# A change to a kernel

A Trainium2 kernel in Tile for eight cores. Each change is traced through the code before it is run; then its result is given, and at the end why.

## The inputs

From the reference program:

~~~python
D_MODEL = 1024
BATCH = 1
SEQ = 512
DEPTH = 2
N_MIXERS = 2
N_SSD = (DEPTH + 1) // 2
N_GMLP = DEPTH // 2
SSD_EXPAND = 2
SSD_INNER = SSD_EXPAND * D_MODEL
SSD_HEADDIM = 64
SSD_HEADS = SSD_INNER // SSD_HEADDIM
SSD_GROUPS = 8
SSD_STATE = 128
SSD_CONV_DIM = SSD_INNER + 2 * SSD_GROUPS * SSD_STATE
SSD_IN_DIM = 2 * SSD_INNER + 2 * SSD_GROUPS * SSD_STATE + SSD_HEADS
CONV_K = 4
CHUNK = 128
DT_MIN = 0.001
DT_MAX = 0.1
GMLP_INNER = 2 * D_MODEL
GMLP_GROUPS = 16
GMLP_GROUP_DIM = GMLP_INNER // GMLP_GROUPS
GMLP_CHUNK = 128
FFN_DIM = int(math.ceil((8 * D_MODEL / 3) / 256) * 256)
PLE_DIM = 256
RMS_EPS = 1e-6
LN_EPS = 1e-5
kernel_name = 'hybrid_ssd_gmlp_trunk'
_first_inputs = setup_float32
_narrow_inputs = setup_float32
~~~

The reference program's inputs, by name, type and shape, before any split over the cores:

~~~text
x: bfloat16 [1, 512, 1024]
p: bfloat16 [2, 1, 512, 256]
norm_mix: bfloat16 [2, 1024]
norm_ffn: bfloat16 [2, 1024]
ssd_w_in: bfloat16 [1, 1024, 6176]
ssd_conv_w: bfloat16 [1, 4, 4096]
ssd_conv_b: bfloat16 [1, 4096]
ssd_dt_bias: bfloat16 [1, 32]
ssd_a_log: bfloat16 [1, 32]
ssd_d: bfloat16 [1, 32]
ssd_norm_w: bfloat16 [1, 2048]
ssd_w_out: bfloat16 [1, 2048, 1024]
gmlp_w_in: bfloat16 [1, 1024, 4096]
gmlp_b_in: bfloat16 [1, 4096]
gmlp_ln_w: bfloat16 [1, 2048]
gmlp_ln_b: bfloat16 [1, 2048]
gmlp_w_s: bfloat16 [1, 16, 128, 128]
gmlp_b_s: bfloat16 [1, 16, 128]
gmlp_w_out: bfloat16 [1, 2048, 1024]
ffn_w_gate: bfloat16 [2, 1024, 2816]
ffn_w_up: bfloat16 [2, 1024, 2816]
ffn_w_down: bfloat16 [2, 2816, 1024]
ple_w_proj: bfloat16 [2, 256, 1024]
ple_norm: bfloat16 [2, 1024]
ple_gate_norm: bfloat16 [2, 1024]
ple_w_gate: bfloat16 [2, 1024, 1024]
final_norm: bfloat16 [1024]
~~~

## The kernel

This version passes the check below. Parts that the changes do not touch are left out, as marked.

~~~python
from concourse import mybir
import concourse.bass as bass
BF = mybir.dt.bfloat16
HF = mybir.dt.float16
F32 = mybir.dt.float32
ALU = mybir.AluOpType
ACT = mybir.ActivationFunctionType
AX = mybir.AxisListType
G = [list(range(8))]
W8 = ("core_a", "core_b", "hbm")
NP = 2
BUFS = {"esq": 1, "ew": 1, "ot": 1, "rws": 1, "sqx": 1, "rwf": 1, "sg": 3}
ROW_TILES = ("esq", "ew", "rws", "rwf", "a2s", "nsq", "nhw", "nrs", "hns")
SSD_TILES = ("sqx", "rh", "dtv", "dtn", "cbm", "wm", "xd", "xe", "bt", "sd", "g", "y1", "gs", "gss", "gn")
HOP = 0.12
class Steps:
    def __init__(self):
        self.free = {"PE": 0.3, "DVE": 0.3, "ACT": 0.3, "POOL": 1.3, "DMA": 1.2}
        self.writes, self.live, self.done = {}, [], {}
        self.end, self.cols, self.ticks, self.log = 0.0, {}, {}, []
    def pe_rate(self, t):
        k = int(t / 3.413)
        if self.cols.get(k - 1, 0) < 3060:
            return 1200.0
        return 2400.0 if self.cols.get(k - 2, 0) < 3060 else 1950.0
    def span(self, ap):
        dims = ap.ap
        width = dims[0][0] or 1
        lo = ap.offset % width if isinstance(ap.offset, int) else 0
        return lo, lo + sum((n - 1) * st for st, n in dims[1:]) + 1
    def ready(self, ap):
        lo, hi = self.span(ap)
        w = self.writes.get(ap.name, {})
        if (lo, hi) in w:
            return w[lo, hi]
        return max((t for (a, b), t in w.items() if a < hi and b > lo), default=0.0)
    def note(self, eng, op, outs, ins, dur=None, after=0.0):
        n = outs[0].free_size()
        dep = max([self.ready(a) for a in ins] + [0.0])
        t = max(self.free[eng], dep + HOP if dep else 0.0, after)
        if eng == "PE":
            n = ins[-1].free_size() if op == "matmul" else n
            if str(ins[0].dtype).endswith("32"):
                n *= 4
            dur = max(n / self.pe_rate(t), 0.026)
            k = int(t / 3.413)
            self.cols[k] = self.cols.get(k, 0) + n
        elif eng == "DVE":
            dur = 0.07 + n * (0.00105 if op in ("tensor_tensor", "scalar_tensor_tensor", "tensor_copy") else 0.0008)
        elif eng == "ACT":
            dur = 0.17 + n * 0.0007
        elif eng == "POOL":
            dur = 0.51 + 0.15 * (n - 1) if outs[0].ap[0][1] <= 128 and n <= 2 else 0.14 + n * 0.0017
        self.free[eng] = t + dur
        self.end = max(self.end, t + dur)
        for o in outs:
            self.writes.setdefault(o.name, {})[self.span(o)] = t + dur
    def move(self, dst, src, nbytes, rate, lat, after=0.0):
        t = max(self.free["DMA"], after)
        if src is not None:
            t = max(t, self.ready(src) + 0.45)
        self.free["DMA"] = t + nbytes / rate
        self.end = max(self.end, self.free["DMA"] + lat)
        self.writes.setdefault(dst.name, {})[self.span(dst)] = self.free["DMA"] + lat
    def add(self, gen, prio):
        self.live.append([gen, prio, self.free["PE"], None])
    def fire(self, name, lat=0.0):
        self.done[name] = self.end + HOP
    def run(self):
        while self.live:
            for th in self.live:
                if th[3] is not None and th[3] in self.done:
                    th[2], th[3] = max(th[2], self.done[th[3]]), None
            free = [th for th in self.live if th[3] is None]
            now = max(self.free["PE"], min(th[2] for th in free))
            th = min((th for th in free if th[2] <= now), key=lambda th: (th[1], th[2]))
            self.end = th[2]
            try:
                r = next(th[0])
            except StopIteration:
                self.live.remove(th)
                continue
            if isinstance(r, str):
                th[3] = r
                continue
            th[2] = self.end + HOP if r[1] else now
            if len(r) > 2:
                th[1] = r[2]
class Engine:
    def __init__(self, steps, real, eng):
        self.steps, self.real, self.eng, self.last = steps, real, eng, None
    def __getattr__(self, op):
        f = getattr(self.real, op)
        def call(*a, **k):
            r = f(*a, **k)
            self.last = r
            if op in ("dma_start", "partition_id", "preload_act_table", "preload_act_table_set", "memset", "affine_select"):
                return r
            aps = [x for x in list(a) + [v for n, v in k.items() if n not in ("out", "accum_out")] if hasattr(x, "free_size")]
            outs = [k[n] for n in ("out", "accum_out") if n in k]
            if "out" not in k:
                outs, aps = [aps[0]] + outs, aps[1:]
            if op == "bn_aggr" or op == "bn_stats":
                self.steps.note(self.eng, op, outs, aps, after=self.steps.free[self.eng])
            else:
                self.steps.note(self.eng, op, outs, aps)
            return r
# ... lines 108 to 124 left out
def kernel(tc, ins, outs):
    nc = tc.nc
    E = Steps()
    V, S, P, T = (Engine(E, r, e) for r, e in ((nc.vector, "DVE"), (nc.scalar, "ACT"), (nc.gpsimd, "POOL"), (nc.tensor, "PE")))
    out = outs[0]
    def dep(later, earlier):
        tc.add_manual_dep(
            later.ins,
            earlier.ins.name,
            mybir.DependencyInfo(mybir.DependencyClass.Sync, mybir.DependencyReason.DATA),
            reason="issue order",
        )
# ... lines 137 to 140 left out
    ):
# ... lines 142 to 144 left out
        tmp0 = tmp_cm.__enter__()
        class wk:
            @staticmethod
            def tile(shape, dt, name):
                return (tmp0 if name in SSD_TILES else common if name in ROW_TILES else late_cm[1]).tile(shape, dt, name=name, bufs=BUFS.get(name, 2))
        early_cm = tc.sbuf_pool(name="early", bufs=1)
        ep = early_cm.__enter__()
        def ct(shape, dt=BF, name=None):
            return pools[-1].tile(shape, dt, name=name)
        def et(shape, dt=BF, name=None):
            return ep.tile(shape, dt, name=name)
        def pt(shape, dt=F32, tag="a", name="pa"):
            return ps.tile(shape, dt, tag=tag, name=name, bufs={"a": 4, "t": 2, "s": 2}[tag])
        xr = et([128, 4, 1024], name="xr")
        xin = ins["x"][0].rearrange("(j p) d -> p j d", p=128)
        r2 = lambda a: a.rearrange("l (k c) -> (l k) c", c=128)
        onesf = ct([128, 128], name="onesf")
        V.memset(onesf[:], 1.0)
        warm = ct([128, 256], name="warm")
        V.memset(warm[:], 0.0)
        ident = ct([128, 128], name="ident")
        P.affine_select(out=ident[:], in_=onesf[:], pattern=[[-1, 128]], compare_op=ALU.is_equal, fill=0.0, base=0, channel_multiplier=1)
        def D(out, in_):
            r = nc.sync.dma_start(out=out, in_=in_)
            n = out.partition_size() * out.free_size() * 2
            run = in_.ap[-1][1] * 2
            E.move(out, None, n, 335e3 if run >= 512 else 180e3, 0.9, E.free["PE"] if E.live else 0.0)
            return r
        vr0 = ct([8, 128], name="vr0")
        vr1 = ct([22, 128], name="vr1")
        vr2 = ct([68, 128], name="vr2")
        hv = ct([128, 3, 4], name="hv")
        D(out=xr[:, 0:2, :], in_=xin[:, 0:2, :])
        S.dma_start(out=vr0[:], in_=r2(ins["norm_mix"][0:1, :]))
        S.dma_start(out=hv[:, 1, :], in_=ins["ssd_a_log"][0:1, :].to_broadcast((128, 4)))
        S.dma_start(out=hv[:, 0, :], in_=ins["ssd_dt_bias"][0:1, :].to_broadcast((128, 4)))
# ... lines 181 to 188 left out
        for m in range(2):
            D(out=vr1[4 * m : 4 * m + 4, :], in_=cw[:, bass.ds(pid * 256 + 128 * m, 128)])
        D(out=xr[:, 2:4, :], in_=xin[:, 2:4, :])
        for m in range(2):
            D(out=vr1[8 + 4 * m : 12 + 4 * m, :], in_=cw[:, bass.ds(pid * 128 + 2048 + 1024 * m, 128)])
        wb = et([128, 8, 128], name="wb")
        D(out=wb[:], in_=w_in[:, bass.ds(pid * 128 + 4096, 128)].rearrange("(k p) c -> p k c", p=128))
        D(out=vr1[16:18, :], in_=r2(ins["ssd_conv_b"][:, bass.ds(pid * 256, 256)]))
        D(out=vr1[18:20, :], in_=ins["ssd_conv_b"].rearrange("l (b c) -> (l b) c", c=1024)[2:4, bass.ds(pid * 128, 128)])
        D(out=vr1[20:22, :], in_=r2(ins["ssd_norm_w"]))
        wc = et([128, 8, 128], name="wc")
        D(out=wc[:], in_=w_in[:, bass.ds(pid * 128 + 5120, 128)].rearrange("(k p) c -> p k c", p=128))
        D(out=hv[:, 2, :], in_=ins["ssd_d"][0:1, :].to_broadcast((128, 4)))
        wz = et([128, 8, 256], name="wz")
        D(out=wz[:], in_=w_in[:, bass.ds(pid * 256, 256)].rearrange("(k p) c -> p k c", p=128))
        wo = et([128, 2, 1024], name="wo")
        D(out=wo[:], in_=ins["ssd_w_out"][0].rearrange("(m p) c -> p m c", p=128))
        xo = et([16, 4, 1024], name="xo")
        D(out=xo[:], in_=ins["x"][0].rearrange("(j c i) d -> i j c d", j=4, c=8)[:, :, bass.ds(pid, 1), :].rearrange("i j c d -> i j (c d)"))
        D(out=vr2[0:8, :], in_=r2(ins["norm_mix"][1:2, :]))
        D(out=vr2[8:24, :], in_=r2(ins["norm_ffn"]))
        D(out=vr2[24:40, :], in_=r2(ins["ple_norm"]))
        D(out=vr2[40:56, :], in_=r2(ins["ple_gate_norm"]))
        D(out=vr2[56:64, :], in_=ins["final_norm"][:].rearrange("(k c) -> k c", c=128))
        D(out=vr2[64:66, :], in_=r2(ins["gmlp_b_in"][:, bass.ds(pid * 256, 256)]))
        D(out=vr2[66:68, :], in_=r2(ins["gmlp_ln_w"]))
        po = et([16, 2, 4, 256], name="po")
        for l in range(2):
            D(out=po[:, l], in_=ins["p"][l, 0].rearrange("(j c i) d -> i j c d", j=4, c=8)[:, :, bass.ds(pid, 1), :].rearrange("i j c d -> i j (c d)"))
        tri = ct([128, 128], name="tri")
        P.affine_select(out=tri[:], in_=onesf[:], pattern=[[1, 128]], compare_op=ALU.is_ge, fill=0.0, base=0, channel_multiplier=-1)
        stri = ct([128, 128], name="stri")
        P.affine_select(out=stri[:], in_=onesf[:], pattern=[[-1, 128]], compare_op=ALU.is_gt, fill=0.0, base=0, channel_multiplier=1)
        mhalf = ct([128, 64], F32, name="mhalf")
        V.memset(mhalf[:], -0.5)
        def rsqrt(dst, src):
            p, n = src.shape
            P.tensor_tensor(dst, src, mhalf[0:p, 0:n], ALU.pow)
        wg, wu, wd, wpg, wpp = [], [], [], [], []
        def load_ffn(l):
            g = ct([128, 8, 352], name=f"wg{l}")
            d1 = nc.sync.dma_start(out=g[:], in_=ins["ffn_w_gate"][l].rearrange("(k p) c -> p k c", p=128))
            u = ct([128, 8, 352], name=f"wu{l}")
            nc.sync.dma_start(out=u[:], in_=ins["ffn_w_up"][l].rearrange("(k p) c -> p k c", p=128))
            d = ct([128, 3, 1024], name=f"wd{l}")
            nc.sync.dma_start(out=d[:, 0:2, :], in_=ins["ffn_w_down"][l][0:256, :].rearrange("(k p) c -> p k c", p=128))
            nc.sync.dma_start(out=d[0:96, 2, :], in_=ins["ffn_w_down"][l][256:352, :])
            wg.append(g), wu.append(u), wd.append(d)
        def load_ple(l):
            pp = ct([128, 2, 1024], name=f"wpp{l}")
            nc.sync.dma_start(out=pp[:], in_=ins["ple_w_proj"][l].rearrange("(k p) c -> p k c", p=128))
            pg = ct([128, 8, 1024], name=f"wpg{l}")
            for q in range(2):
                nc.sync.dma_start(out=pg[:, 4 * q : 4 * q + 4, :], in_=ins["ple_w_gate"][l].rearrange("(k p) c -> p k c", p=128)[:, 4 * q : 4 * q + 4, :])
            wpp.append(pp), wpg.append(pg)
        gw = []
        load_ffn(0)
# ... lines 246 to 256 left out
        for q in range(NP):
            for s in range(4):
                if s < 2:
                    a2a_d[s, q] = ct([128, 8, 256], HF if s == 0 else BF, name=f"a2a{s}_{q}")
                    ag_d[s, q] = ct([128, 8, 8, 32], HF, name=f"ag{s}_{q}")
                    shared += [a2a_d[s, q][:], ag_d[s, q][:]]
                else:
                    a2a_d[s, q], ag_d[s, q] = a2a_d[1, q], ag_d[s - 2, q]
            st_d[q] = ct([128, 8, 12], F32, name=f"st{q}")
            shared.append(st_d[q][:])
            for j in range(2):
                fin_d[q, j] = ag_d[0, q][:].rearrange("p r o t -> p (r o t)").bitcast(BF)[:, 1024 * j : 1024 * j + 1024]
        with tc.collective(replica_groups=G, shared_outs=shared, sems=11 * NP) as cc:
            sems = list(cc.sems)
            def send(dst, src, **kw):
                sem = sems.pop(0)
                n = dst.partition_size() * dst.free_size() * (4 if str(dst.dtype).endswith("32") else 2)
                E.move(dst, src, n, 360e3, 0.45)
                inc = cc.remote_dma_broadcast_einops(dst, src, remote_sem=sem, **kw)
                cc.wait_inc(sem, inc, acquire=[dst])
            pwm = pt([128, 256], F32, "s", "pss")
            for i in range(13):
                T.matmul(pwm[:], onesf[:], warm[:], start=True, stop=True)
            identf = ct([128, 128], F32, name="identf")
            V.tensor_copy(identf[:], ident[:])
            identh = ct([128, 128], HF, name="identh")
            V.tensor_copy(identh[:], ident[:])
            nm0 = ct([128, 8], F32, name="nm0")
            pv = pt([128, 8], BF, "t", "pt")
            T.transpose(pv[:], vr0[:], ident[0:8, 0:8])
            V.tensor_copy(nm0[:], pv[:])
            vec1 = ct([128, 22], F32, name="vec1")
            vec = ct([128, 68], F32, name="vec")
            nmix = [nm0[:], vec[:, 0:8]]
            nffn = [vec[:, 8:16], vec[:, 16:24]]
            nple = [vec[:, 24:32], vec[:, 32:40]]
            nplg = [vec[:, 40:48], vec[:, 48:56]]
            nfin = vec[:, 56:64]
            def vecs(dst, src):
                n = dst.shape[1]
                pv = pt([128, n], BF, "t", "pt")
                T.transpose(pv[:], src[:], ident[0:n, 0:n])
                V.tensor_copy(dst[:], pv[:])
            hnT = et([128, 8, 512], HF, name="hnT")
            pre = et([128, 4, 515], HF, name="pre")
            V.memset(pre[:, :, 0:3], 0.0)
            rsb = et([128, 512], F32, name="rsb")
            ssx = ct([128, 4], F32, name="ssx")
            rsx = ct([128, 4], F32, name="rsx")
            def x_stats(q):
                for j in (2 * q, 2 * q + 1):
                    sqx = wk.tile([128, 1024], BF, name="sqx")
                    S.activation(sqx[:], xr[:, j, :], ACT.Square, accum_out=ssx[:, j : j + 1])
            def x_half(q):
                for k2 in range(4):
                    px = pt([128, 2, 256], BF, "t", "pt")
                    for kk in range(2):
                        k = 2 * k2 + kk
                        for jj in range(2):
                            T.transpose(px[:, kk, 128 * jj : 128 * jj + 128], xr[:, 2 * q + jj, 128 * k : 128 * k + 128], ident[:])
                    for kk in range(2):
                        k = 2 * k2 + kk
                        if kk and q:
                            S.activation(hnT[:, k, 256 * q : 256 * q + 256], px[:, kk, :], ACT.Copy, scale=nmix[0][:, k : k + 1])
                        else:
                            V.tensor_scalar(hnT[:, k, 256 * q : 256 * q + 256], px[:, kk, :], nmix[0][:, k : k + 1], None, ALU.mult)
                    yield 0.4, 0
            def x_rs(q):
                sl = slice(2 * q, 2 * q + 2)
                V.tensor_scalar(rsx[:, sl], ssx[:, sl], 1.0 / 1024, 1e-6, ALU.mult, ALU.add)
                rsqrt(rsx[:, sl], rsx[:, sl])
            def x_rsb(q):
                pb = pt([128, 256], F32, "s", "pss")
                for jj in range(2):
                    T.matmul(pb[:, 128 * jj : 128 * jj + 128], rsx[:, 2 * q + jj : 2 * q + jj + 1].to_broadcast((128, 128)), identf[:], start=True, stop=True)
                S.copy(rsb[:, 256 * q : 256 * q + 256], pb[:])
            dg = et([128, 4, 4, 128], HF, name="dg")
            dD = et([128, 2, 128], HF, name="dD")
            aneg = ct([128, 4], F32, name="aneg")
            def conv_setup():
                for c in range(4):
                    P.tensor_tensor(
                        dg[:, c, :, :],
                        ident[:].unsqueeze(1).to_broadcast((128, 4, 128)),
                        vec1[:, 4 * c : 4 * c + 4].unsqueeze(2).to_broadcast((128, 4, 128)),
                        ALU.mult,
                    )
                for m in range(2):
                    P.tensor_tensor(
                        dD[:, m, :].rearrange("p (h c) -> p h c", c=64),
                        ident[:].rearrange("p (h c) -> p h c", c=64),
                        hv[:, 2, 2 * m : 2 * m + 2].unsqueeze(2).to_broadcast((128, 2, 64)),
                        ALU.mult,
                    )
# ... lines 351 to 355 left out
            def decay():
                pd = pt([128, 4, 4], F32, "s", "pss")
                for j in range(4):
                    for k in range(8):
                        T.matmul(pd[:, j, :], hnT[:, k, 128 * j : 128 * j + 128], wdt[:, k, :], start=k == 0, stop=k == 7)
                yield 0.8, 0
                yield "rs1"
                v = wk.tile([128, 4, 4], F32, name="dtv")
                na = wk.tile([128, 4, 4], F32, name="dtn")
# ... lines 365 to 375 left out
                for j in range(4):
                    for i, mt in enumerate((tri, stri, onesf)):
                        T.matmul(pm[:, j, 4 * i : 4 * i + 4], mt[:], dab[:, j, :], start=True, stop=True)
                S.activation(sm[:], pm[:], ACT.Exp)
                yield 0.3, 0
                for j in range(4):
                    rh = wk.tile([128, 4, 128], BF, name="rh")
                    (P if j % 2 else V).tensor_tensor(
                        rh[:],
                        tri[:].unsqueeze(1).to_broadcast((128, 4, 128)),
                        dab[:, j, :].unsqueeze(2).to_broadcast((128, 4, 128)),
                        ALU.mult,
                    )
                    yield 0, 0.5
                    pl = pt([128, 512], F32, "s", "pss")
                    T.matmul(pl[:], stri[:], rh[:], start=True, stop=True)
                    S.activation(Lm[:, j, :], pl[:], ACT.Exp)
                S.preload_act_table(ACT.Silu)
                E.fire("decay")
                yield 0, 0
            def aneg_setup():
                S.activation(aneg[:], hv[:, 1, :], ACT.Exp)
                V.tensor_scalar(aneg[:], aneg[:], -1.0, None, ALU.mult)
            h = ct([128, 8, 64], F32, name="h")
            pT = ct([128, 4, 64], name="pT")
            def own_rows():
                px = pt([128, 8, 64], BF, "t", "pt")
                for o in range(8):
                    for j in range(4):
                        T.transpose(px[:, o, 16 * j : 16 * j + 16], xo[:, j, 128 * o : 128 * o + 128], ident[0:16, 0:16])
                V.tensor_copy(h[:], px[:])
                px = pt([128, 4, 64], BF, "t", "pt")
                for l in range(2):
                    for k in range(2):
                        for j in range(4):
                            T.transpose(px[:, 2 * l + k, 16 * j : 16 * j + 16], po[:, l, j, 128 * k : 128 * k + 128], ident[0:16, 0:16])
                V.tensor_copy(pT[:], px[:])
            xbc = et([128, 4, 512], HF, name="xbc")
            sz = et([128, 4, 256], F32, name="sz")
            yT = et([128, 2, 512], HF, name="yT")
            st = et([128, 4, 256], name="st")
            waiting = []
            def in_xbc(q, cs):
                t0, N = 256 * q, 256
                for c in cs:
                    w = (wx[:, :, 0:128], wx[:, :, 128:256], wb[:], wc[:])[c]
                    pp = pt([128, N])
                    for k in range(8):
                        T.matmul(pp[:], w[:, k, :], hnT[:, k, t0 : t0 + N], start=k == 0, stop=k == 7)
                    waiting.append((q, c, pp))
                    yield 1.05, 0
            def evac_thread():
                n = 0
                for q in range(2):
# ... lines 430 to 432 left out
                    for c in range(4):
                        while not waiting:
                            yield 0, 0.3
                        q_, c_, pp = waiting.pop(0)
                        assert (q_, c_) == (q, c)
                        V.tensor_tensor(pre[:, c, 3 + 256 * q : 259 + 256 * q], pp[:], rsb[:, 256 * q : 256 * q + 256], ALU.mult)
                        yield 0, 0
                    E.fire(f"pre{q}")
            def rs_thread():
                for q in range(2):
                    x_stats(q)
                    yield 0, 1
                    x_rs(q)
                    yield 0, 1
                    E.fire(f"rs{q}")
            def conv(q):
                t0, N = 256 * q, 256
                for c in range(4):
                    pp = pt([128, N])
                    for t in range(4):
                        T.matmul(pp[:], dg[:, c, t, :], pre[:, c, t0 + t : t0 + t + N], start=t == 0, stop=t == 3)
                    S.activation(xbc[:, c, t0 : t0 + N], pp[:], ACT.Silu, bias=vec1[:, 16 + c : 17 + c])
                    yield 0.53, 0
            def in_z(q):
                for j in (2 * q, 2 * q + 1):
                    pp = pt([128, 256])
                    for k in range(8):
                        T.matmul(pp[:], hnT[:, k, 128 * j : 128 * j + 128], wz[:, k, :], start=k == 0, stop=k == 7)
                    S.activation(sz[:, j, :], pp[:], ACT.Silu, scale=rsx[:, j : j + 1])
                    yield 1.05, 0
            hb = lambda a: a.unsqueeze(2).to_broadcast((128, 4, 64))
            h4 = lambda a: a.rearrange("p (h c) -> p h c", c=64)
            sds = {}
            def ssd_chunk(j):
                cs = slice(128 * j, 128 * j + 128)
                B, C = xbc[:, 2, cs], xbc[:, 3, cs]
                ptk = pt([128, 384], HF, "t", "pt")
                for c in range(3):
                    T.transpose(ptk[:, 128 * c : 128 * c + 128], xbc[:, c, cs], identh[:])
                pcb = pt([128, 128], F32, "s", "pss")
                T.matmul(pcb[:], B, C, start=True, stop=True)
                xd = wk.tile([128, 256], BF, name="xd")
                V.tensor_tensor(h4(xd[:]), h4(ptk[:, 0:256]), hb(dt[:, j, :]), ALU.mult)
                bt = wk.tile([128, 128], BF, name="bt")
                S.copy(bt[:], ptk[:, 256:384])
                cbm = wk.tile([128, 128], BF, name="cbm")
                V.tensor_tensor(cbm[:], pcb[:], tri[:], ALU.mult)
                wm = wk.tile([128, 4, 128], BF, name="wm")
                V.tensor_tensor(wm[:], Lm[:, j, :].rearrange("p (h l) -> p h l", l=128), cbm[:].unsqueeze(1).to_broadcast((128, 4, 128)), ALU.mult)
                yield 0.3, 0.6
                xe = wk.tile([128, 256], BF, name="xe")
# ... lines 484 to 487 left out
                if j < 3:
                    pst = pt([128, 256])
                    T.matmul(pst[:], bt[:], xe[:], start=True, stop=True)
                py = pt([128, 256])
                for m in range(2):
                    T.matmul(py[:, 128 * m : 128 * m + 128], xbc[:, m, cs], dD[:, m, :], start=True, stop=False, skip_group_check=True)
                    for hh in (2 * m, 2 * m + 1):
                        T.matmul(py[:, 64 * hh : 64 * hh + 64], wm[:, hh, :], xd[:, 64 * hh : 64 * hh + 64], start=False, stop=True, skip_group_check=True)
                if j > 0:
                    pyo = pt([128, 256])
                    T.matmul(pyo[:], C, st[:, j, :], start=True, stop=True)
                if j == 0:
                    S.copy(st[:, 1, :], pst[:])
                elif j < 3:
                    V.tensor_tensor(st[:, j + 1, :], sds[j][:], pst[:], ALU.add)
                g = wk.tile([128, 256], F32, name="g")
                if j > 0:
                    y1 = wk.tile([128, 256], F32, name="y1")
                    V.tensor_tensor(h4(y1[:]), h4(pyo[:]), hb(sm[:, j, 0:4]), ALU.mult)
                    V.tensor_tensor(y1[:], y1[:], py[:], ALU.add)
                    V.tensor_tensor(g[:], y1[:], sz[:, j, :], ALU.mult)
                else:
                    V.tensor_tensor(g[:], py[:], sz[:, j, :], ALU.mult)
                yield 0.6, 0.6
                if j < 2:
                    sds[j + 1] = wk.tile([128, 256], F32, name="sd")
                    P.tensor_tensor(h4(sds[j + 1][:]), h4(st[:, j + 1, :]), hb(sm[:, j + 1, 8:12]), ALU.mult)
                E.fire(f"st{j + 1}", 0.3)
                yield 0, 0.6
                gs = wk.tile([128, 256], BF, name="gs")
                ss = wk.tile([128, 1], F32, name="gss")
                S.activation(gs[:], g[:], ACT.Square, accum_out=ss[:])
                yield 0, 0.7
                V.tensor_scalar(ss[:], ss[:], 1.0 / 256, 1e-5, ALU.mult, ALU.add)
                yield 0, 0.25
                rsqrt(ss[:], ss[:])
                yield 0, 0.7
                gn = wk.tile([128, 256], HF, name="gn")
                V.tensor_scalar(gn[:], g[:], ss[:], None, ALU.mult)
                yield 0, 0.35
                pg = pt([128, 2, 128], HF, "t", "pt")
                for m in range(2):
                    T.transpose(pg[:, m, :], gn[:, 128 * m : 128 * m + 128], identh[:])
                for m in range(2):
                    V.tensor_scalar(yT[:, m, cs], pg[:, m, :], vec1[:, 20 + m : 21 + m], None, ALU.mult)
                yield 0.13, 0.6
            def partial_send(s, q, rows, movs):
                src = wk.tile([128, 8, 8, 32], HF if s == 0 else BF, "a2s")
                for o2 in range(4):
                    pp = pt([128, 2, 256])
                    for oo in range(2):
                        o = 2 * o2 + oo
                        for i, (w, mv) in enumerate(zip(rows, movs)):
                            T.matmul(pp[:, oo, :], w[:, 128 * o : 128 * o + 128], mv, start=i == 0, stop=i == len(movs) - 1)
                    dst = src[:, :, 2 * o2 : 2 * o2 + 2, :].rearrange("p s o t -> p o s t")
                    sv = pp[:].rearrange("p o (s t) -> p o s t", t=32)
                    if o2 % 2:
                        S.copy(dst, sv)
                    else:
                        V.tensor_copy(dst, sv)
                    yield 0.265 * len(movs), 0.7 if o2 == 3 else 0
                send(a2a_d[s, q][:], src[:].rearrange("p s o t -> p s (o t)"), rearrange="R p S f -> S p R f")
                yield 0, 3.0, q / 10
            def rows_of(q):
                return h[:, :, 32 * q : 32 * q + 32]
            def reduce_rows(s, q):
                pp = pt([128, 8, 32])
                for r in range(8):
                    T.matmul(pp[:].rearrange("p o t -> p (o t)"), ident[:], a2a_d[s, q][:, r, :], start=r == 0, stop=r == 7)
                hr = rows_of(q)
                V.tensor_tensor(hr, hr, pp[:], ALU.add)
                yield 1.05, 0.6
            def square_rows(q):
                sq = wk.tile([128, 8, 32], BF, name="nsq")
                S.activation(sq[:], rows_of(q), ACT.Square)
                return sq
            def spread(rs, nt):
                pb = pt([128, nt], F32, "s", "pss")
                T.matmul(pb[:], rs[:].to_broadcast((nt, 128)), identf[0:nt, 0:nt], start=True, stop=True)
                return pb
            def norm_rs(q, nt=32, sq=None, up=1.0):
                if sq is None:
                    sq = square_rows(q)
                    yield 0, 0.5
                pn = pt([nt, 1], F32, "s", "pss")
                for o in range(8):
                    T.matmul(pn[:], sq[:, o, :], onesf[:, 0:1], start=o == 0, stop=o == 7)
                rs = wk.tile([nt, 1], F32, name="nrs")
                V.tensor_scalar(rs[:], pn[:], 1.0 / 1024 / up**2, 1e-6 / up**2, ALU.mult, ALU.add)
# ... lines 577 to 580 left out
            def norm_send(s, q, w):
                hr = rows_of(q)
                hw = wk.tile([128, 8, 32], F32, name="nhw")
                P.tensor_tensor(hw[:], hr, w.unsqueeze(2).to_broadcast((128, 8, 32)), ALU.mult)
                rs = yield from norm_rs(q)
                pb = spread(rs, 32)
                hn = wk.tile([128, 8, 32], HF, name="hns")
                V.tensor_tensor(hn[:], hw[:], pb[:].unsqueeze(1).to_broadcast((128, 8, 32)), ALU.mult)
                yield 0.1, 0.5
                send(ag_d[s, q][:].rearrange("p r o t -> p r (o t)"), hn[:].rearrange("p o t -> p (o t)"), repeat="R p f -> S p R f")
                yield 0, 2.7, 2 + s + q / 10
            def ffn(l, s_in, s_out, q):
                d = ag_d[s_in, q]
                mid = wk.tile([128, 3, 256], BF, name="mid")
                for t in range(3):
                    M = 128 if t < 2 else 96
# ... lines 597 to 602 left out
                    sg = wk.tile([128, 256], F32, name="sg")
                    S.activation(sg[:M, :], pgu[:M, 0, :], ACT.Silu)
                    V.tensor_tensor(mid[:M, t, :], sg[:M, :], pgu[:M, 1, :], ALU.mult)
                    yield 1.05, t == 2
                rows = [wd[l][:, 0, :], wd[l][:, 1, :], wd[l][0:96, 2, :]]
                movs = [mid[:, 0, :], mid[:, 1, :], mid[0:96, 2, :]]
                yield from partial_send(s_out, q, rows, movs)
            eh = ct([128, 2, 8, 64], F32, name="eh")
            def ple_embed(l):
                pe = pt([128, 8, 64])
                for o in range(8):
                    for k in range(2):
                        T.matmul(pe[:, o, :], wpp[l][:, k, 128 * o : 128 * o + 128], pT[:, 2 * l + k, :], start=k == 0, stop=k == 1)
                sq = wk.tile([128, 8, 64], BF, name="esq")
                S.activation(sq[:], pe[:], ACT.Square)
                ew = wk.tile([128, 8, 64], F32, name="ew")
                V.scalar_tensor_tensor(ew[:], pe[:], 0.5, nple[l].unsqueeze(2).to_broadcast((128, 8, 64)), ALU.mult, ALU.mult)
                yield 0.55, 1.0
                rs = yield from norm_rs(0, 64, sq)
                pb = spread(rs, 64)
                V.tensor_tensor(eh[:, l, :, :], ew[:], pb[:].unsqueeze(1).to_broadcast((128, 8, 64)), ALU.mult)
                yield 0.1, 0
            def ple(l, q):
                hr = rows_of(q)
                e = eh[:, l, :, 32 * q : 32 * q + 32]
                hg = wk.tile([128, 8, 32], HF, name="hg")
# ... lines 629 to 632 left out
                for o in range(8):
# ... lines 634 to 638 left out
                    if o == 3:
                        next(pn)
                        base = wk.tile([128, 8, 32], F32, name="pbase")
# ... lines 642 to 648 left out
                rb = wk.tile([128, 32], F32, name="prb")
                V.tensor_copy(rb[:], pb[:])
                th = wk.tile([128, 8, 32], F32, name="pth")
# ... lines 652 to 660 left out
            def gmlp_setup():
                pw = pt([128, 2, 128], BF, "t", "pt")
                for g in range(2):
                    T.transpose(pw[:, g, :], wsn[:, g, :], ident[:])
                V.tensor_tensor(wsT[:], pw[:], tri[:].unsqueeze(1).to_broadcast((128, 2, 128)), ALU.mult)
                yield 0.15, 0.8
                prs = pt([128, 2, 128], F32, "s", "pss")
                for g in range(2):
                    T.matmul(prs[0:1, g, :], onesf[:, 0:1], wsT[:, g, :], start=True, stop=True)
                rws = wk.tile([1, 2, 2, 128], BF, name="rws")
                rwf = wk.tile([1, 2, 128], F32, name="rwf")
                V.tensor_copy(rwf[:], prs[0:1, :, :])
                V.tensor_copy(rws[:, 0, :, :], rwf[:])
                V.tensor_tensor(rws[:, 1, :, :], rwf[:], rws[:, 0, :, :], ALU.subtract)
                yield 0.15, 1.2
                pc = pt([128, 2, 128], F32, "s", "pss")
                for g in range(2):
                    gs = slice(128 * g, 128 * g + 128)
                    T.matmul(pc[:, g, :], lnbr[:, gs], rws[:, 0, g, :], start=True, stop=False)
                    T.matmul(pc[:, g, :], lnbr[:, gs], rws[:, 1, g, :], start=False, stop=False)
                    T.matmul(pc[:, g, :], onesf[0:1, :], bsr[:, g, :], start=False, stop=True)
                V.tensor_copy(Cg[:], pc[:])
                yield 0.4, 0
            def gmlp(q):
                d = ag_d[1, q]
                wgi, wgo = gw
                vv = wk.tile([128, 2, 256], F32, name="vv")
                bst = wk.tile([128, 2, 6], F32, name="bst")
                uu = wk.tile([128, 2, 256], BF, name="uu")
                def gather(jj):
                    dc = wk.tile([128, 8, 128], HF, name="dc")
                    V.tensor_copy(dc[:].rearrange("p k (r i) -> p k r i", i=16), d[:, :, :, 16 * jj : 16 * jj + 16].rearrange("p r k i -> p k r i"))
                    return dc
                def v_part(jj, dc):
                    pp = pt([128, 256])
                    for k in range(8):
                        T.matmul(pp[:], dc[:, k, :], wgi[:, k, 256:512], start=k == 0, stop=False)
                    T.matmul(pp[:], onesf[0:1, :], bvv[:], start=False, stop=True)
                    S.activation(vv[:, jj, :], pp[:], ACT.Gelu)
                    V.bn_stats(bst[:, jj, :], vv[:, jj, :])
                def u_part(g):
                    pu = pt([128, 256])
                    for k in range(8):
                        T.matmul(pu[:], wgi[:, k, 128 * g : 128 * g + 128], d[:, :, k, :], start=k == 0, stop=k == 7)
                    S.activation(
                        uu[:, g, :].rearrange("p (j r i) -> p r j i", j=2, i=16),
                        pu[:].rearrange("p (r j i) -> p r j i", j=2, i=16),
                        ACT.Gelu,
                        bias=vec[:, 64 + g : 65 + g],
                    )
                dc = gather(0)
# ... lines 712 to 722 left out
                mv = wk.tile([128, 2, 2], F32, name="mv")
                rs = wk.tile([128, 2], F32, name="lrs")
                vn = wk.tile([128, 2, 256], BF, name="vn")
                agg = wk.tile([128, 2, 8, 6], F32, name="agg")
# ... lines 727 to 736 left out
                gm = wk.tile([128, 2, 256], BF, name="gm")
                for g in range(2):
                    pm = pt([128, 2, 128])
                    for jj in range(2):
                        T.matmul(pm[:, jj, :], vn[:, jj, 128 * g : 128 * g + 128], wsT[:, g, :], start=True, stop=True)
                    m1 = wk.tile([128, 2, 128], F32, name="m1")
                    V.scalar_tensor_tensor(m1[:], pm[:], vec[:, 66 + g : 67 + g], Cg[:, g, :].unsqueeze(1).to_broadcast((128, 2, 128)), ALU.mult, ALU.add)
                    V.tensor_tensor(gm[:, g, :], m1[:].rearrange("p j t -> p (j t)"), uu[:, g, :], ALU.mult)
                yield 0.28, 1.6
                movs = [gm[:, g, :].rearrange("p (j r i) -> p r j i", j=2, i=16) for g in range(2)]
                yield from partial_send(2, q, [wgo[:, g, :] for g in range(2)], movs)
            def final_rows(q):
                hr = rows_of(q)
                hw = wk.tile([128, 8, 32], HF, name="hg")
# ... lines 751 to 756 left out
                for i in range(2):
                    for o in range(4):
                        T.matmul(pf[i][:, 128 * o : 128 * o + 128], hw[:, 4 * i + o, :], identh[:], start=True, stop=True)
                next(pn)
                try:
# ... lines 762 to 765 left out
                ot = wk.tile([32, 1024], BF, name="ot")
                V.tensor_scalar(ot[:, 0:512], pf[0][:], rs[:], None, ALU.mult)
                S.activation(ot[:, 512:1024], pf[1][:], ACT.Copy, scale=rs[:])
                yield 0, 0.8
                for j in range(2):
                    send(fin_d[q, j], ot[16 * j : 16 * j + 16, :], repeat="R p f -> S (R p) f")
                yield 0, 2.0
                for j in range(2):
                    c = 2 * q + j
                    D(out=out[0, 128 * c : 128 * c + 128, :], in_=fin_d[q, j])
            def front():
                yield from x_half(0)
                yield from in_xbc(0, (0,))
                yield from x_half(1)
                E.fire("x1")
                vecs(vec1, vr1)
                conv_setup()
                yield from in_xbc(0, (1, 2, 3))
                yield from in_xbc(1, (0,))
                yield "pre0"
                yield from in_xbc(1, (1, 2, 3))
                yield "decay"
                yield from conv(0)
                E.fire("conv0", 0.4)
                yield from in_z(0)
                yield from conv(1)
                E.fire("conv1", 0.4)
                yield from in_z(1)
                vecs(vec, vr2)
                own_rows()
                yield 1.2, 0
                E.fire("own", 0.4)
            def decay_thread():
                yield "x1"
                aneg_setup()
                yield from decay()
            left = [0, 1]
            def chunk_thread(j):
                yield f"conv{j // 2}"
                yield "decay"
                yield from ssd_chunk(j)
                E.fire(f"y{j}")
            def part(q):
                for j in range(2):
                    yield f"y{2 * q + j}"
                movs = [yT[:, m, 256 * q : 256 * q + 256].rearrange("p (j r i) -> p r j i", j=2, i=16) for m in range(2)]
                yield from partial_send(0, q, [wo[:, m, :] for m in range(2)], movs)
                left.remove(q)
                if not left:
                    switch()
                yield "own"
                yield from reduce_rows(0, q)
                yield from norm_send(0, q, nffn[0])
                yield "late"
                yield from ffn(0, 0, 1, q)
                yield "embed0"
                yield from reduce_rows(1, q)
                yield from ple(0, q)
                yield from norm_send(1, q, nmix[1])
                yield from gmlp(q)
                yield from reduce_rows(2, q)
# ... lines 827 to 831 left out
            def switch():
                early_cm.__exit__(None, None, None)
                tmp_cm.__exit__(None, None, None)
                late_cm.append(tc.sbuf_pool(name="late", bufs=1, reuse_waits="tile"))
                pools.append(late_cm[0].__enter__())
                late_cm.append(pools[-1])
                E.fire("late")
                E.add(load_thread(), -2)
            def load_thread():
# ... lines 841 to 846 left out
                pp = ct([128, 2, 1024], name="wpp1")
                pg = ct([128, 8, 1024], name="wpg1")
                gw.extend((wgi, wgo))
                wg.append(g), wu.append(u), wd.append(d), wpp.append(pp), wpg.append(pg)
                kp = lambda a: a.rearrange("(k p) c -> p k c", p=128)
                gin = ins["gmlp_w_in"][0]
# ... lines 853 to 859 left out
                    for i in range(2):
                        jobs.append((t[:, 4 * i : 4 * i + 4, :], kp(ins[n][1])[:, 4 * i : 4 * i + 4, :]))
                jobs.append((d[:, 0:2, :], kp(ins["ffn_w_down"][1][0:256, :])))
                jobs.append((d[0:96, 2, :], ins["ffn_w_down"][1][256:352, :]))
                for i in range(4):
                    jobs.append((pg[:, 2 * i : 2 * i + 2, :], kp(ins["ple_w_gate"][1])[:, 2 * i : 2 * i + 2, :]))
                for n, (dst, src) in enumerate(jobs):
                    dep(D(out=dst, in_=src), T.last)
                    if n == 3:
                        E.fire("wpp1")
                    yield 0, 2.6
            def embed_thread():
                yield "own"
                yield from ple_embed(0)
                E.fire("embed0")
                yield from gmlp_setup()
                yield "wpp1"
                yield from ple_embed(1)
            E.add(front(), 8)
            E.add(rs_thread(), -2)
            E.add(evac_thread(), -2)
            E.add(decay_thread(), -1)
            for j in range(4):
                E.add(chunk_thread(j), 1 + j / 10)
            for q in range(NP):
                E.add(part(q), 1 + q / 10)
            E.add(embed_thread(), 2.5)
            with tc.manual_schedule(engines={getattr(mybir.EngineType, e) for e in ("PE", "DVE", "Activation", "Pool", "SP")}):
                E.run()
            late_cm[0].__exit__(None, None, None)
~~~

## The check

Each version is built for the chip and then run in the instruction-level simulator with its race detector on. The run must end, and the outputs must be finite and agree with the reference within bounds. A version can fail by a data race, a semaphore race, a deadlock, NaN or inf, wrong values, a read of memory that it has not written, or a refusal by the build. The simulator fills memory that was never written with NaN and refuses most reads of bytes that still belong to an earlier tile. Tile gives a tile its slot at its first write; tiles of one tag take their slots in the order in which the code first writes them, while other ready work may be reordered; a deadlock over slots is found when the kernel is built.

## Change 1, to the kernel above

~~~diff
--- before.py
+++ after.py
@@ -9,7 +9,7 @@
 G = [list(range(8))]
 W8 = ("core_a", "core_b", "hbm")
 NP = 2
-BUFS = {"esq": 1, "ew": 1, "ot": 1, "rws": 1, "sqx": 1, "rwf": 1, "sg": 3}
+BUFS = {"esq": 1, "ew": 1, "ot": 1, "rws": 1, "sqx": 1, "rwf": 1, "sg": 3, "g": 4, "gss": 4}
 ROW_TILES = ("esq", "ew", "rws", "rwf", "a2s", "nsq", "nhw", "nrs", "hns")
 SSD_TILES = ("sqx", "rh", "dtv", "dtn", "cbm", "wm", "xd", "xe", "bt", "sd", "g", "y1", "gs", "gss", "gn")
 HOP = 0.12
@@ -17,9 +17,9 @@
     def __init__(self):
         self.free = {"PE": 0.3, "DVE": 0.3, "ACT": 0.3, "POOL": 1.3, "DMA": 1.2}
         self.writes, self.live, self.done = {}, [], {}
-        self.end, self.cols, self.ticks, self.log = 0.0, {}, {}, []
+        self.end, self.cols, self.filler = 0.0, {}, None
     def pe_rate(self, t):
-        k = int(t / 3.413)
+        k = int((t + 8.6) / 3.4133)
         if self.cols.get(k - 1, 0) < 3060:
             return 1200.0
         return 2400.0 if self.cols.get(k - 2, 0) < 3060 else 1950.0
@@ -43,7 +43,7 @@
             if str(ins[0].dtype).endswith("32"):
                 n *= 4
             dur = max(n / self.pe_rate(t), 0.026)
-            k = int(t / 3.413)
+            k = int((t + 8.6) / 3.4133)
             self.cols[k] = self.cols.get(k, 0) + n
         elif eng == "DVE":
             dur = 0.07 + n * (0.00105 if op in ("tensor_tensor", "scalar_tensor_tensor", "tensor_copy") else 0.0008)
@@ -74,6 +74,9 @@
             free = [th for th in self.live if th[3] is None]
             now = max(self.free["PE"], min(th[2] for th in free))
             th = min((th for th in free if th[2] <= now), key=lambda th: (th[1], th[2]))
+            if self.filler is not None and th[2] < 1e6:
+                while self.free["PE"] < th[2] - 0.35:
+                    self.filler()
             self.end = th[2]
             try:
                 r = next(th[0])
@@ -202,6 +205,7 @@
         wz = et([128, 8, 256], name="wz")
         D(out=wz[:], in_=w_in[:, bass.ds(pid * 256, 256)].rearrange("(k p) c -> p k c", p=128))
         wo = et([128, 2, 1024], name="wo")
+        woh = wo[:].rearrange("p m c -> p (m c)").bitcast(HF).rearrange("p (m c) -> p m c", m=2)
         D(out=wo[:], in_=ins["ssd_w_out"][0].rearrange("(m p) c -> p m c", p=128))
         xo = et([16, 4, 1024], name="xo")
         D(out=xo[:], in_=ins["x"][0].rearrange("(j c i) d -> i j c d", j=4, c=8)[:, :, bass.ds(pid, 1), :].rearrange("i j c d -> i j (c d)"))
@@ -277,6 +281,11 @@
             pwm = pt([128, 256], F32, "s", "pss")
             for i in range(13):
                 T.matmul(pwm[:], onesf[:], warm[:], start=True, stop=True)
+            def start_fillers():
+                pw = pt([128, 256], F32, "t", "pt")
+                def filler():
+                    T.matmul(pw[:], onesf[:], warm[:], start=True, stop=True)
+                E.filler = filler
             identf = ct([128, 128], F32, name="identf")
             V.tensor_copy(identf[:], ident[:])
             identh = ct([128, 128], HF, name="identh")
@@ -316,10 +325,7 @@
                             T.transpose(px[:, kk, 128 * jj : 128 * jj + 128], xr[:, 2 * q + jj, 128 * k : 128 * k + 128], ident[:])
                     for kk in range(2):
                         k = 2 * k2 + kk
-                        if kk and q:
-                            S.activation(hnT[:, k, 256 * q : 256 * q + 256], px[:, kk, :], ACT.Copy, scale=nmix[0][:, k : k + 1])
-                        else:
-                            V.tensor_scalar(hnT[:, k, 256 * q : 256 * q + 256], px[:, kk, :], nmix[0][:, k : k + 1], None, ALU.mult)
+                        V.tensor_scalar(hnT[:, k, 256 * q : 256 * q + 256], px[:, kk, :], nmix[0][:, k : k + 1], None, ALU.mult)
                     yield 0.4, 0
             def x_rs(q):
                 sl = slice(2 * q, 2 * q + 2)
@@ -392,6 +398,8 @@
                     S.activation(Lm[:, j, :], pl[:], ACT.Exp)
                 S.preload_act_table(ACT.Silu)
                 E.fire("decay")
+                for m in range(2):
+                    P.tensor_scalar(woh[:, m, :], wo[:, m, :], vec1[:, 20 + m : 21 + m], None, ALU.mult)
                 yield 0, 0
             def aneg_setup():
                 S.activation(aneg[:], hv[:, 1, :], ACT.Exp)
@@ -445,6 +453,9 @@
                     x_rs(q)
                     yield 0, 1
                     E.fire(f"rs{q}")
+                vecs(vec1, vr1)
+                conv_setup()
+                E.fire("dg")
             def conv(q):
                 t0, N = 256 * q, 256
                 for c in range(4):
@@ -528,8 +539,7 @@
                 pg = pt([128, 2, 128], HF, "t", "pt")
                 for m in range(2):
                     T.transpose(pg[:, m, :], gn[:, 128 * m : 128 * m + 128], identh[:])
-                for m in range(2):
-                    V.tensor_scalar(yT[:, m, cs], pg[:, m, :], vec1[:, 20 + m : 21 + m], None, ALU.mult)
+                S.copy(yT[:, :, cs], pg[:])
                 yield 0.13, 0.6
             def partial_send(s, q, rows, movs):
                 src = wk.tile([128, 8, 8, 32], HF if s == 0 else BF, "a2s")
@@ -778,23 +788,18 @@
                 yield from in_xbc(0, (0,))
                 yield from x_half(1)
                 E.fire("x1")
-                vecs(vec1, vr1)
-                conv_setup()
                 yield from in_xbc(0, (1, 2, 3))
                 yield from in_xbc(1, (0,))
                 yield "pre0"
                 yield from in_xbc(1, (1, 2, 3))
-                yield "decay"
+                yield "pre1"
+                yield "dg"
                 yield from conv(0)
                 E.fire("conv0", 0.4)
                 yield from in_z(0)
                 yield from conv(1)
                 E.fire("conv1", 0.4)
                 yield from in_z(1)
-                vecs(vec, vr2)
-                own_rows()
-                yield 1.2, 0
-                E.fire("own", 0.4)
             def decay_thread():
                 yield "x1"
                 aneg_setup()
@@ -809,7 +814,7 @@
                 for j in range(2):
                     yield f"y{2 * q + j}"
                 movs = [yT[:, m, 256 * q : 256 * q + 256].rearrange("p (j r i) -> p r j i", j=2, i=16) for m in range(2)]
-                yield from partial_send(0, q, [wo[:, m, :] for m in range(2)], movs)
+                yield from partial_send(0, q, [woh[:, m, :] for m in range(2)], movs)
                 left.remove(q)
                 if not left:
                     switch()
@@ -869,7 +874,13 @@
                         E.fire("wpp1")
                     yield 0, 2.6
             def embed_thread():
-                yield "own"
+                yield "y1"
+                vecs(vec, vr2)
+                own_rows()
+                yield 1.2, 0
+                E.fire("own", 0.4)
+                yield "y3"
+                start_fillers()
                 yield from ple_embed(0)
                 E.fire("embed0")
                 yield from gmlp_setup()
~~~

### Trace

1. Hunks, in order.
 - `BUFS`: "g" and "gss" go from 2 to 4 slots in the SSD pool `tmp0`.
 - `Steps.__init__`: `ticks` and `log` go, `filler` comes. `pe_rate` and `note` use shifted windows.
 - `run`: a `filler()` loop stands before each thread step.
 - `woh`: an fp16 view of the bytes of `wo`.
 - `start_fillers`: a PSUM tile of tag "t", [128,256] F32, written by repeated matmuls.
 - `x_half`: all evacuations go to VectorE.
 - `decay`: two GpSimd `tensor_scalar` from `wo` into `woh`, scaled by `vec1[:, 20 + m]`.
 - `rs_thread`: takes over `vecs(vec1, vr1)`, `conv_setup()` and fires "dg".
 - `ssd_chunk`: one ScalarE copy of `pg` into `yT`.
 - `front`: waits "pre1" and "dg" instead of "decay"; its tail with `own_rows` goes.
 - `part`: uses `woh`.
 - `embed_thread`: takes `vecs(vec, vr2)` and `own_rows` after "y1", then fillers after "y3".

2. `g` is [128,256] F32, 1024 bytes per partition. Two more slots add 2048 bytes; `gss` adds two padded 32-byte slots. The total cannot be formed from the printed lines, and the growth is small. The printed lines use neither `ticks` nor `log`; lines 108 to 124 are left out.

3. Does the filler loop end? `while self.free["PE"] < th[2] - 0.35` calls a matmul whose `note` adds at least 256/2400 = 0.107 to `free["PE"]`. `memset` returns before `note`, and `onesf` and `warm` are written only by it, so `ready` is 0 and no dependency moves the time. Each trip advances, and `self.end = th[2]` afterwards restores the end. The loop is finite.

4. Does the filler tile starve tag "t"? The tag has 2 slots and `pw` holds one from its first write to the last filler. It is created after "y3". The later printed user is `gmlp_setup` (`pw`, read by `V.tensor_tensor` in the same step). It keeps its slot only within one step, so one slot serves it. The allocation of `pf` in `final_rows` and parts of `ffn` and `ple` are left out; their tags are not guessed. The default of `pt` is "a".

5. Filler operands: `onesf` and `warm` are BF, output F32, 256 columns, 1 KiB, so one bank. `start=True` clears flags over its own bank only; the Trainium skill on PSUM gives the zero region as that bank and the quadrants written. No other live tile shares the bank, since PSUM tiles are padded to one. Nothing reads `pw`, so its finite result is harmless.

6. Who writes `vec1` before its readers? For q = 1, `rs_thread` does `E.fire("rs1")` and with no yield runs `vecs(vec1, vr1)`, `conv_setup()` and `E.fire("dg")`. No other thread can be picked in between. `conv(0)` comes after `yield "dg"`, so `dg` and the bias are issued. `decay` passes `yield "rs1"` before its later steps, so `vec1[:, 20]` and `[:, 21]` are issued as well. Closed by the missing yield.

7. `woh` bytes: `wo` is [128,2,1024] BF, 4096 bytes; the fp16 view has the same shape. For m = 0 bytes 0 to 2047 are read and written in place at equal element width, for m = 1 bytes 2048 to 4095. GpSimd touches SBUF only, and the scalar is a [128,1] F32 column. Element-for-element overlap destroys nothing unread. The readers, `partial_send(0, ...)`, follow "y" events, which follow "decay"; the scaling is issued in the very step that fires "decay". Tile orders the matmuls behind it through the tile's accesses.

8. Numbers: formerly sum of wo·(w·gn); now sum of (wo·w)·gn. The norm weight of inner index 128m+p is `vec1[p, 20+m]`, and row p of `woh[:, m]` is that same index. The algebra is equal, and fp16 keeps more mantissa than bf16. The copy `yT[:, :, cs]` from `pg` has shape [128,2,128] on both sides, with a PSUM read and an SBUF write legal on ScalarE.

9. `own_rows` reads `xo` and `po` of the early pool. Can `switch()` close that pool first? `switch()` runs after both `partial_send(0, ...)`, the second of which needs "y2" and "y3". `embed_thread` has priority 2.5 and is ready at "y1". Chunks 2 and 3 still yield `0, 0.7`, `0, 0.25`, `0, 0.7` and so on; after each, `th[2]` becomes the end plus HOP. When both chunks wait and `part(0)` waits too, priority 2.5 is next ahead of `front` at 8. An overtaking would need no such gap in either chain, which the modelled latencies make improbable. `vec` is issued in the same step, before `E.fire("own")`, on which every `norm_send` depends.

10. `conv(0)` no longer waits for "decay". It reads `pre`, `dg` and `vec1`, closed by "pre0", "pre1" and "dg". Silu may now run between the Exp activations of `decay`; this costs table loads. The Trainium skill on ScalarE says a compiler pass puts a load before each activation that needs one, so values hold.

11. `sz` must be issued before `g` reads it. Chunk 0 needs `sz[:, 0, :]` from `in_z(0)`, which follows "conv0" at priority 8. Chunks also wait for "decay", so `front` now tends to be further ahead than before. For chunk 2, `in_z(1)` follows "conv1" with no yield between, so `sz[:, 2, :]` is issued in the step that fires it; the tile for chunk 3 must slip in while the chunks wait. Chunk part 1 models `wm` at 0.07 + 512·0.00105 = 0.61 after `xd` 0.34 and `cbm` 0.20, leaving about 1 µs of PE slack. Lines 484 to 487 are left out, so any wait there is unseen. No read before write is shown.

12. Slots of `xd`, `bt`, `cbm` and `wm` are still 2. If chunk 2's first part were issued before chunk 0's second, its `xd` on VectorE would wait for chunk 0's matmul. That needs "conv1" to fire within about 1.5 µs of chunk 0's start. After "conv0", `in_z(0)` and `conv(1)` take 16·256 columns each, about 1.7 µs each at full clock. So the danger exists only where "decay" fires near or after "conv1". By rough count `decay` needs four rounds of roughly 1.3 µs plus its chain, about 10 µs after "x1", against about 12.5 µs for "conv1". It is open but not shown.

13. The wider `g` window: `g` lives from its write to `gn`, across several yields, and chunks 2 and 3 can write `g` before chunk 0's `gn`. With 4 slots for 4 chunks no `g` or `gss` write waits. `gs`, `y1` and `gn` each finish within a step or adjacent steps, and `sd` has only two tiles, for two slots.

14. `x_half` on VectorE: `px` has two readers in the same step, with the same scales as before. `vecs` in `rs_thread` takes a "t" slot whose readers are already issued, so no cycle arises there.

15. Weighing: no certain fault appears. The leading possibility is a slot deadlock among chunks (step 12), then late issue of `sz`. The riskiest new access is the in-place `woh` scaling, closed by `for m in range(2)` standing in the step that fires "decay" and by `vecs` standing unyielded behind "rs1". The forecast is a pass.

Verdict before the run: it passes the check (chance of passing: 69 in 100).

### Result

The version passed the check.

## Why change 1 passed

A near version deadlocked:

~~~text
concourse.bass_interp.DeadlockException: Deadlock detected!
Tile g_696 (needed by I-700, InstTensorTensor from kernel.py::98) is waiting for a slot of tag 'g' (without tag= or offset=, a tile's tag is its name) of pool 'tmp0' (bufs=2); all of that tag's slots are held by g_595, g_632.
If the tiles on a line above must be live at the same time, raise bufs= for their tag or give some of them another tag.
Core 0, ins I-706, InstTensorScalarPtr from kernel.py::98 deadlocked waiting for instruction I-700, InstTensorTensor from kernel.py::98 to start in instruction I-706
[cut]
~~~

From that version to this one:

~~~diff
--- before.py
+++ after.py
@@ -10,5 +10,5 @@
 W8 = ("core_a", "core_b", "hbm")
 NP = 2
-BUFS = {"esq": 1, "ew": 1, "ot": 1, "rws": 1, "sqx": 1, "rwf": 1, "sg": 3}
+BUFS = {"esq": 1, "ew": 1, "ot": 1, "rws": 1, "sqx": 1, "rwf": 1, "sg": 3, "g": 4, "gss": 4}
 ROW_TILES = ("esq", "ew", "rws", "rwf", "a2s", "nsq", "nhw", "nrs", "hns")
 SSD_TILES = ("sqx", "rh", "dtv", "dtn", "cbm", "wm", "xd", "xe", "bt", "sd", "g", "y1", "gs", "gss", "gn")
@@ -793,4 +793,5 @@
                 yield "pre0"
                 yield from in_xbc(1, (1, 2, 3))
+                yield "pre1"
                 yield "dg"
                 yield from conv(0)
~~~

The place most likely to break was the `g` slots. A chunk writes `g` and reads it last in `V.tensor_scalar(gn[:], g[:], ss[:], None, ALU.mult)`, several yields later. The change drops `yield "decay"` from `front`, so the convolutions can be issued before the chunks become ready, and more chunks can then overlap.

With `bufs=2` the near version issued a third `g` while two were held: `g_696` waits for a slot and "all of that tag's slots are held by g_595, g_632". The waiting `InstTensorTensor` stands on the in-order VectorE queue. I-706, an `InstTensorScalarPtr`, waits for I-700 to start. The cut message does not name the reader of a held slot; likely an older chunk's `gn` product, or a step it needs, stands behind I-700, so the slot cannot be freed.

`"g": 4` gives each of the four chunks its own slot, so no `g` write waits. `"gss": 4` does the same for the statistic that `gn` also reads. `yield "pre1"` also differs: it holds `conv(0)` until both halves of `pre` are evacuated in issue order. Which of the two edits would suffice alone is not run.

On a chip. No chip run of this version is shown, and a pass in the simulator leaves that open.

The trace in hindsight. The forecast was right. Step 13 decided it: "With 4 slots for 4 chunks no `g` or `gss` write waits."

Step 12 says "take 16·256 columns each, about 1.7 µs each at full clock": `in_z(0)` is 2 tiles of 8 matmuls, 4096 columns, 1.7 µs at 2400; `conv(1)` is 4 tiles of 4 matmuls, also 4096, so that count stands, but "about 10 µs after "x1"" and "about 12.5 µs" have no printed sum behind them and were guesses.

The result settles its doubt on `xd` and the doubt on `sz` in step 11: neither stopped this build. Step 9's order of `own_rows` before `switch()` rested on modelled gaps; the run passed. Steps 2, 4 and 11 touch left-out lines.

To carry over. When a change removes a wait that kept pipelined chunks apart, count for each tag how many tiles can be live between first write and last read or write in issue order, and compare that with its `bufs`.
